# A change to a kernel

A Trainium2 kernel in raw Bass. Each change is traced through the code before it is run; then its result is given, and at the end why.

## The inputs

From the reference program:

~~~python
D_MODEL = 1024
BATCH = 1
SEQ = 256
DEPTH = 2
D_MIX = D_MODEL
D_POOL = D_MIX // 2
POOL_WINDOWS = (2, 4, 8, 16)
N_POOL_GROUPS = len(POOL_WINDOWS)
POOL_GROUP_DIM = D_POOL // N_POOL_GROUPS
D_ATTN = D_MIX - D_POOL
NA_HEAD_DIM = 32
NA_HEADS = D_ATTN // NA_HEAD_DIM
D_IN = D_POOL + 3 * D_ATTN
GRID_W = 64
NA_KH_MAX = 8
NA_KW = 16
D_FF = 4 * D_MODEL
N_EXPERTS = 8
TOP_K = 2
D_FF_EXPERT = (7 * D_MODEL) // 2
MOE_BLOCK = 256
RMS_EPS = 1e-6
N_DENSE = (DEPTH + 1) // 2
N_MOE = DEPTH // 2
kernel_name = 'hybrid_pool_natten_moe_encoder'
_drawn_inputs = setup_inputs
def setup_inputs(seed: int = 0) -> dict:
    key = jax.random.key(seed)
    ks = jax.random.split(key, 17)
    f32 = jnp.float32
    def nrm(k, shape, scale):
        return jax.random.normal(k, shape, f32) * scale
    def gain(k, shape):
        return 1.0 + 0.05 * jax.random.normal(k, shape, f32)
    return {
        'x': nrm(ks[0], (BATCH, SEQ, D_MODEL), 1.0),
        'mix_norm_pre': gain(ks[1], (DEPTH, D_MODEL)),
        'mix_norm_post': gain(ks[2], (DEPTH, D_MODEL)),
        'ffn_norm_pre': gain(ks[3], (DEPTH, D_MODEL)),
        'ffn_norm_post': gain(ks[4], (DEPTH, D_MODEL)),
        'w_in': nrm(ks[5], (DEPTH, D_MODEL, D_IN), D_MODEL ** -0.5),
        'pool_w': nrm(ks[6], (DEPTH, N_POOL_GROUPS, POOL_GROUP_DIM, POOL_GROUP_DIM), POOL_GROUP_DIM ** -0.5),
        'pool_scale': gain(ks[7], (DEPTH, D_POOL)),
        'na_rpb': nrm(ks[8], (DEPTH, NA_HEADS, 2 * NA_KH_MAX - 1, 2 * NA_KW - 1), 0.1),
        'w_out': nrm(ks[9], (DEPTH, D_MIX, D_MODEL), D_MIX ** -0.5),
        'dense_w_gate': nrm(ks[10], (N_DENSE, D_MODEL, D_FF), D_MODEL ** -0.5),
        'dense_w_up': nrm(ks[11], (N_DENSE, D_MODEL, D_FF), D_MODEL ** -0.5),
        'dense_w_down': nrm(ks[12], (N_DENSE, D_FF, D_MODEL), D_FF ** -0.5),
        'moe_router': nrm(ks[13], (N_MOE, D_MODEL, N_EXPERTS), D_MODEL ** -0.5),
        'moe_w_gate': nrm(ks[14], (N_MOE, N_EXPERTS, D_MODEL, D_FF_EXPERT), D_MODEL ** -0.5),
        'moe_w_up': nrm(ks[15], (N_MOE, N_EXPERTS, D_MODEL, D_FF_EXPERT), D_MODEL ** -0.5),
        'moe_w_down': nrm(ks[16], (N_MOE, N_EXPERTS, D_FF_EXPERT, D_MODEL), D_FF_EXPERT ** -0.5),
    }
def setup_inputs(seed=0):
    import zlib
    import numpy as np
    out = dict(_drawn_inputs(seed))
    spreads = {}
    factors = {}
    for name, (base, spread) in spreads.items():
        noise = np.random.default_rng([zlib.crc32(name.encode()), seed]).standard_normal(out[name].shape)
        drawn = base * np.exp(spread * noise) if base else spread * noise
        out[name] = __import__('jax').numpy.asarray(drawn.astype(out[name].dtype))
    for name, factor in factors.items():
        out[name] = (out[name] * factor).astype(out[name].dtype)
    return out
~~~

## The kernel

This version passes the check below. Parts that the changes do not touch are left out, as marked.

~~~python
from contextlib import ExitStack
import concourse.bass as bass
from concourse import mybir
from concourse.alu_op_type import AluOpType as ALU
ACT = mybir.ActivationFunctionType
AX = mybir.AxisListType
F32 = mybir.dt.float32
F32R = mybir.dt.float32r
I32 = mybir.dt.int32
P = 128
D = 1024
DT = D // P
S = 256
NT = S // P
DEPTH = 2
C4 = 512
# ... lines 17 to 76 left out
K_ID, K_TRI, K_ONE = 0, P, 2 * P
# ... lines 78 to 87 left out
K_SUM = K_EPS + 1
K_ALL = K_SUM + NE
def mixing_first_load(layer):
    return layer * (MIX_LOADS + DENSE_LOADS)
def hybrid_encoder(nc, x, mix_pre, mix_post, ffn_pre, ffn_post, w_in, pool_w, pool_scale, rpb,
                   w_out, d_gate, d_up, d_down, router, e_gate, e_up, e_down, consts, out):
    with ExitStack() as ctx:
        def sem(name):
            return ctx.enter_context(nc.semaphore(name))
# ... lines 97 to 111 left out
        kT = sb("kT", [P, 4, S])
# ... lines 113 to 131 left out
        cst = sb("cst", [P, K_ALL])
# ... lines 133 to 163 left out
        dhid_lo = sb("dhid_lo", [P, 4, S], F32R, over="kT")
# ... lines 165 to 175 left out
        ident = cst[:, K_ID:K_ID + P]
        tri = cst[:, K_TRI:K_TRI + P]
        ones = cst[:, K_ONE:K_ONE + P]
        iota = cst[:, K_IOTA:K_IOTA + P]
        key_off = cst[:, K_KEY:K_KEY + NE]
        item_rank = cst[:, K_RANK:K_RANK + NE]
        numbers = cst[:, K_EID:K_EID + NE]
        caps = cst[:, K_CAP:K_CAP + NE]
        quad_sum = cst[:, K_SUM:K_SUM + NE]
        mask = cst[:, K_MASK:K_MASK + 2 * WIN].rearrange("p (b j) -> p b j", b=2)
        edge = cst[:, K_EDGE:K_EDGE + 64].rearrange("p (g s e) -> p g s e", g=4, s=2)
        before = cst[:, K_LT:K_LT + 64].rearrange("p (e f) -> p e f", e=NE)
# ... lines 188 to 200 left out
            return views + [token_order(pd[:, b * C4 + m0 * P:b * C4 + m1 * P])]
        def probs(g):
            return (prob, prob_b)[g // 4][:, g % 2]
        def pt(k):
            t = pt01 if k < 2 else pt23
            return t[:, k % 2, :].rearrange("p (k m q) -> p k m q", k=2, m=4)
        def columns_half(ap, c):
            return ap.rearrange("p (t n) -> p t n", t=DT)[:, :, c * C2:(c + 1) * C2]
        def halves(seq, rows_first):
            out_ = []
            for c in range(2):
                n = 2 * seq + c
                src = ring[:, seq % RING, :]
                hi, lo = w_hi[:, n % STAGE, :], w_lo[:, n % STAGE, :]
                if rows_first:
                    out_.append((src[:, c * 8 * C2:(c + 1) * 8 * C2], hi, lo))
                else:
                    out_.append((columns_half(src, c), hi.rearrange("p (t n) -> p t n", t=DT),
                                 lo.rearrange("p (t n) -> p t n", t=DT)))
            return out_
        def rows_first(seq):
            j = seq % (MIX_LOADS + DENSE_LOADS)
            return 4 <= j < MIX_LOADS or (j >= MIX_LOADS and DENSE[j - MIX_LOADS][0] == "down")
        psum = ctx.enter_context(nc.psum_tensor("psum", [P, 8 * C4], F32))
        pa, pb, pc, pd = (psum[:, 2 * C4 * n:2 * C4 * (n + 1)] for n in range(4))
        half_landed = [sem(f"half_landed{i}") for i in range(2)]
        w_landed = [sem(f"w_landed{i}") for i in range(RING)]
        unit_landed = [sem(f"unit_landed{i}") for i in range(SLOTS)]
        unit_done = sem("unit_done")
        hi_ready = sem("hi_ready")
        first_hi = sem("first_hi")
# ... lines 232 to 237 stand in the diff
        gpre0_landed = sem("gpre0_landed")
        gpre_landed = sem("gpre_landed")
        gpost_landed = sem("gpost_landed")
        router_landed = sem("router_landed")
        rwords_landed = [[sem(f"rwords_landed{layer}_{i}") for i in range(4)] for layer in range(DEPTH)]
        bias_part = sem("bias_part")
        zeros_ready = sem("zeros_ready")
        eps_ready = sem("eps_ready")
        cols_tp = sem("cols_tp")
        cols_ready = sem("cols_ready")
        squares = sem("squares")
        rms_pre = sem("rms_pre")
        hs_ready = sem("hs_ready")
        hs_tp = sem("hs_tp")
        hT_hi_ready = sem("hT_hi_ready")
        hT_ready = sem("hT_ready")
        fill_act = sem("fill_act")
        fill_dve = sem("fill_dve")
        qk_done = sem("qk_done")
        scored = sem("scored")
        negmax_ready = sem("negmax_ready")
        exp_done = sem("exp_done")
        prob_ready = sem("prob_ready")
        turned = sem("turned")
        pt_ready = sem("pt_ready")
        pv_done = sem("pv_done")
        pool_step = sem("pool_step")
        delta_ready = sem("delta_ready")
        delta_dve_ready = sem("delta_dve_ready")
        pmix_done = sem("pmix_done")
# ... lines 268 to 284 left out
        count0_done = sem("count0_done")
# ... lines 286 to 318 left out
        def word_buffer(layer, quarter):
            return rwords[quarter % 2] if layer else words0[quarter]
        def load_rwords(eng, layer, quarter):
            n = 4 * layer + quarter
            first = layer * HEADS * RPB_H + 4 * quarter * RPB_H + 7 * RPB_R + RPB_R // 2 - 8
            if layer:
                eng.wait_ge(bias_part, 2 * (n - 1))
            for r in range(ROWS):
                at = first - RPB_R * r - (QC - 1)
                dst = word_buffer(layer, quarter)[QC * r:QC * (r + 1), :]
                if layer:
                    src = bass.AP(rpb.tensor, at, [[1, QC], [1, RW]])
                else:
                    src = bass.AP(rpb.tensor, at, [[1, QC], [RPB_H, 4], [1, SEEN]])
                    dst = dst.rearrange("p (h n) -> p h n", h=4)
                eng.dma_start(dst, src).then_inc(rwords_landed[layer][quarter], 16)
# ... lines 335 to 350 left out
            return slice(Q * j, Q * (j + 1))
        def bank(half, s):
            return (pa, pb, pc)[s][:, half * C4:half * C4 + FJ]
        def ready_count(i, half, s, groups):
            return i * BANKS + (half * TG + (TG if s == groups - 1 else s + 1))
        def bank_step(s, groups):
            return TG - s if s == groups - 1 else 1
        def bank_count(half, s, groups):
            return half * TG + s + 1 if groups == TG else (1, 3, 5)[2 * half + s]
        def count_step(half, s, groups):
            return 1 if groups == TG or half == s == 0 else 2
        def unit_slot(i, u):
            return SLOT_OF[i * UNITS + u] if isinstance(i, int) else u % EXTRA_SLOTS
        def unit_loads(i, u):
            if isinstance(i, int):
                return LOADS[i * UNITS + u]
            return (i - NE) * EXTRA_TURNS + (SLOT_OF.count(u % EXTRA_SLOTS) + u // EXTRA_SLOTS + 1)
        def ends(i):
            return i * 2 - 6
        gather_out = (pa[:, 0:DJ], pa[:, C4:C4 + DJ], pa[:, DJ:2 * DJ])
        down_out = (pd[:, 0:DJ], pd[:, C4:C4 + DJ], pd[:, DJ:2 * DJ])
        comb_out = (pb[:, 0:C4], pb[:, C4:2 * C4], pc[:, 0:C4], pc[:, C4:2 * C4])
        last_out = (pc[:, 0:C4], pc[:, C4:2 * C4], pd[:, 0:C4], pd[:, C4:2 * C4])
        end_out = ((pa[:, 0:DJ], pa[:, C4:C4 + DJ], pb[:, 0:DJ], pb[:, C4:C4 + DJ]),
                   (pc[:, 0:DJ], pc[:, C4:C4 + DJ], pd[:, 0:DJ], pd[:, C4:C4 + DJ]))
        def by_bank(ap):
            return ap.rearrange("p (b n) -> p b n", b=4)
        total = [psum[:, 4 * C4 * t:4 * C4 * (t + 1)].rearrange("p (b n) -> p b n", b=4)[:, :, 0:DJ] for t in range(NT)]
        block = ctx.enter_context(nc.Block())
        @block.sync
# ... lines 381 to 387 stand in the diff
                dst = ring[:, seq % RING, :].rearrange("p (t n) -> p t n", t=tiles)
                if seq < 2:
# ... lines 390 to 401 stand in the diff
                s0 = mixing_first_load(layer)
                wi, wo = by_tile(w_in[layer]), by_tile(w_out[layer])
                for j, c in enumerate((1, 2, 3, 0)):
                    load(s0 + j, wi[:, :, c * C4:(c + 1) * C4], DT)
                load(s0 + 4, wo[:, 4:8, :], 4)
                load(s0 + 5, wo[:, 0:4, :], 4)
                if layer == 0:
                    for j, (what, b) in enumerate(DENSE):
                        cut = slice(b * C4, (b + 1) * C4)
                        if what == "down":
                            load(MIX_LOADS + j, by_tile(d_down[0, cut]), 4)
                        else:
                            w = d_gate if what == "gate" else d_up
                            load(MIX_LOADS + j, by_tile(w[0])[:, :, cut], DT)
            def load_unit(i, expert, u):
                part, v = u // DT, u % DT
                if part == 2:
                    src = e_down[0, expert].rearrange("e (h p t) n -> p (e h) (t n)", h=2, p=P)
                    at = v % HALF_UNITS * UNIT
                    src = src[:, v // HALF_UNITS, at:at + UNIT]
                else:
                    src = (e_gate, e_up)[part][0, expert].rearrange("e (t p) n -> p (e t) n", p=P)[:, v, :]
                slot = unit_slot(i, u)
                sp.dma_start(units[slot][:, :], src).then_inc(unit_landed[slot], 16)
            zeroth = slice(0, 1)
            sp.wait_ge(scored, GROUPS * DEPTH)
            load_unit(0, zeroth, 0)
            sp.wait_ge(delta_dve_ready, DEPTH)
            load_unit(0, zeroth, 1)
            sp.wait_ge(pv_done, GROUPS * DEPTH)
            sp.wait_ge(delta_ready, 3 * DEPTH)
            for u in range(2, 5):
                sp.wait_ge(split_ready, 2 * (MOE0 - 4 + u))
                load_unit(0, zeroth, u)
            for u in range(5, 9):
                sp.wait_ge(half_done, MH - max(7 - u, 0))
                load_unit(0, zeroth, u)
            sp.wait_ge(rms_post, 2 * 3)
            load_unit(0, zeroth, 9)
            sp.wait_ge(h_parked, 16 * NT)
            sp.wait_ge(hs_ready, 2 * 4)
            load_unit(0, zeroth, 10)
            sp.wait_ge(logits_done, 1)
            load_unit(0, zeroth, 11)
            for u in range(SLOTS, UNITS):
                sp.wait_ge(unit_done, TAKEN[u] + 1)
                load_unit(0, zeroth, u)
            sp.wait_ge(order_ready, 1)
            for i in range(1, NE):
                expert = bass.ds(sp.value_load(order[0:1, i:i + 1], min_val=0, max_val=NE - 1), 1)
                for u in range(UNITS):
                    sp.wait_ge(unit_done, TAKEN[i * UNITS + u] + 1)
                    load_unit(i, expert, u)
            sp.wait_ge(unit_done, max(n for n in range(N_UNITS) if SLOT_OF[n] == H_SLOT) + 1)
            sp.dma_start(h[:, :, :], out[0].rearrange("(t p) n -> p t n", p=P)).then_inc(h_back, 16)
            sp.dma_start(gpost[:, :], ffn_post[1].partition_broadcast(P)).then_inc(gpost_back, 16)
            sp.wait_ge(plan_ready, 1)
            extra = sp.value_load(plan[0:1, 7:8], min_val=0, max_val=EXTRA)
            with sp.Fori(0, EXTRA) as n:
                with sp.If(n < extra):
                    expert = bass.ds(sp.value_load(plan[0:1, bass.ds(n, 1)], min_val=0, max_val=NE - 1), 1)
                    for u in range(UNITS):
                        sp.wait_ge(unit_done, (n + NE) * UNITS + max(u - EXTRA_SLOTS + 1, 0))
                        load_unit(n + NE, expert, u)
            for t in range(NT):
                sp.wait_ge(h_ready, 2 * 3 + t + 1)
                sp.dma_start(out[0, t * P:(t + 1) * P, :], h[:, t, :]).then_inc(out_landed, 16)
            sp.wait_ge(out_landed, 16 * NT)
        @block.gpsimd
        def _(pool):
# ... lines 472 to 485 left out
            def build_bias(layer):
                for quarter in range(4):
                    pool.wait_ge(rwords_landed[layer][quarter], 64)
                    for b in range(2):
                        at = word_buffer(layer, quarter)[:, 8 - 8 * b:]
# ... lines 491 to 493 left out
                        first = 8 * (quarter // 2) + quarter % 2
                        pool.tensor_tensor(biasv[:, first:first + 7:2, b], words, m, ALU.add).then_inc(bias_part, 1)
                    if layer and quarter < 2:
                        load_rwords(pool, layer, quarter + 2)
# ... lines 498 to 587 left out
            for layer in range(DEPTH):
                if layer:
                    pool.wait_ge(pmix_done, layer)
                else:
                    pool.wait_ge(cst_landed, 16)
# ... lines 593 to 607 left out
                if layer == 0:
                    load_gpre(2)
                    load_rwords(pool, 1, 0)
                    load_rwords(pool, 1, 1)
# ... lines 612 to 617 left out
        def _(pe):
            mm = pe.matmul
            def product(dst, still, moving, start, stop):
                mm(dst, still[0], moving[0], start=start, stop=False)
                mm(dst, still[0], moving[1], start=False, stop=False)
                return mm(dst, still[1], moving[0], start=False, stop=stop)
# ... lines 624 to 626 left out
            def open_half(n, dsts, half):
                w = [a.rearrange("p (t n) -> p t n", t=DT) for a in (w_hi[:, half % STAGE, :], w_lo[:, half % STAGE, :])]
                pe.wait_ge(hT_hi_ready, 4 * n + 4)
                for part in range(2):
# ... lines 631 to 634 left out
                    for f in range(2):
                        for dt in range(4 * part, 4 * part + 4):
                            mm(dsts[f], w[0][:, dt, f * P:(f + 1) * P], hT_hi[:, dt, :], start=part == f == dt == 0,
                               stop=False, skip_group_check=True)
                for kind, (k, tok) in ((1, (0, hT_lo)), (2, (1, hT_hi))):
                    if kind == 2:
                        pe.wait_ge(split_ready, half + 1)
                    for f in range(2):
                        for dt in range(DT):
                            if kind == 1 and f == 0 and dt % 4 == 0:
                                pe.wait_ge(hT_ready, 4 * n + 3 + dt // 4)
                            ins = mm(dsts[f], w[k][:, dt, f * P:(f + 1) * P], tok[:, dt, :],
                                     start=False, stop=kind == 2 and dt == DT - 1, skip_group_check=True)
                ins.then_inc(half_done, 1)
            def keep_busy(bank, still, moving, n):
                for _ in range(n):
                    mm(bank[:, 0:S], still, moving, start=True, stop=True)
            def transposes(n):
                for t in range(NT):
                    if n and t:
                        keep_busy(pd, ident, cst[:, 0:S], 9)
                    bank = (pc, pd)[t]
                    for dt in range(DT):
                        if dt == 0 and n + t:
                            pe.wait_ge(hs_half, 2 * n + t)
                        elif dt == (4 if n + t else 0):
                            pe.wait_ge(hs_ready, 2 * n + t + 1)
                        ins = pe.transpose(bank[:, dt * P:(dt + 1) * P], hs[:, t, dt * P:(dt + 1) * P], ident)
                        if dt % 4 == 3:
                            ins.then_inc(hs_tp, 1)
            def mixing(layer):
                h0 = 2 * mixing_first_load(layer)
                def fill(f, part):
                    if part == 0 and f >= 2:
                        wait_fill(pe, layer, f - 2)
                    parts = [w.rearrange("p (t n) -> p t n", t=DT) for w in split_half(h0 + f)]
                    dst = pc[:, (f % 2) * C4 + part * C2:(f % 2) * C4 + (part + 1) * C2]
                    for dt in range(DT):
                        tok = (hT_hi[:, dt, :], hT_lo[:, dt, :])
                        if f in (4, 5):
                            still = [a[:, part * P:(part + 1) * P] for a in tok]
                            moving = [w[:, dt, :] for w in parts]
                        else:
                            still = [w[:, dt, part * P:(part + 1) * P] for w in parts]
                            moving = tok
                        ins = product(dst, still, moving, dt == 0, dt == DT - 1)
                    if part == 1:
                        ins.then_inc(half_done, 1)
                def scores(g):
# ... lines 684 to 689 left out
                    for mi in range(2):
                        for ri in range(2):
# ... lines 692 to 694 left out
                            k = kT[rows32, m, :].rearrange("p (r c) -> p r c", r=ROWS)[:, :, WIN0 * b:WIN0 * b + WIN]
                            at = ri * C4 + mi * C2
                            ins = mm(pa[:, at:at + ROWS * WIN], q, k, start=True, stop=True)
                    ins.then_inc(qk_done, 1)
                def turn(g):
# ... lines 700 to 702 left out
                    for kt in range(2):
                        for m in range(4):
                            ins = pe.transpose(pb[:, kt * C4 + m * P:kt * C4 + (m + 1) * P],
                                               probs(g)[:, m, 2 * kt:2 * kt + 2, :].rearrange("p i j -> p (i j)"),
                                               ident)
                    ins.then_inc(turned, 1)
                def values(pair):
# ... lines 710 to 713 left out
                    for mi in range(2):
                        m = 2 * mp + mi
                        for kt in range(2):
                            for rho in range(4):
                                c = (4 * m + rho) * HD
                                probs = pt((2 * pair + rho // 2) % 4)[:, kt, 2 * (rho % 2) + mi, :]
                                ins = mm(pd[HD * rho:HD * (rho + 1), b * C4 + m * P:b * C4 + (m + 1) * P],
                                         vv[:, kt, c:c + HD], probs, start=kt == 0, stop=kt == 1)
                    ins.then_inc(pv_done, 2)
                def project_part(half, et, t, src):
# ... lines 724 to 726 left out
                    for j in range(2):
                        ins = product((pa, pb)[t][:, j * C4:(j + 1) * C4], still,
# ... lines 729 to 739 left out
                def project_last(src):
                    def step(half, et, t, j):
# ... lines 742 to 744 left out
                        return product((pa, pb)[t][:, j * C4:(j + 1) * C4], [a[:, e, t * P:(t + 1) * P] for a in src], w,
# ... lines 746 to 758 left out
                if layer == 0:
                    pe.wait_ge(rows_landed, 16)
                    pe.transpose(pb[:, 0:8], rows[:, :], ident[0:8, 0:8]).then_inc(cols_tp, 1)
                for f in range(4):
# ... lines 763 to 765 left out
                    fill(f, 0)
                    if f == 3:
                        scores(0)
                    fill(f, 1)
                pe.wait_ge(cols_ready, 1)
                for g in range(GROUPS):
                    if g < 7:
                        scores(g + 1)
                    fill(4 + g // 2, g % 2)
# ... lines 775 to 788 left out
                for g in range(4):
                    ins = mm(pc[:, g * S:(g + 1) * S], poolw[:, g, :], delta[:, g, :], start=True, stop=True)
# ... lines 791 to 795 left out
            def dense():
                h0 = 2 * MIX_LOADS
                def down(j, b, c, f, t, n):
# ... lines 799 to 801 left out
                    return product((pa, pb)[t][:, n * C4:(n + 1) * C4], still, w, b == c == f == 0,
# ... lines 803 to 823 left out
                            pe.wait_ge(dhid_ready, 2 * b + c + 1)
                            for t in range(NT):
                                for f in range(2):
                                    for n in range(2):
                                        ins = down(j, b, c, f, t, n)
                        else:
                            parts = [w.rearrange("p (t n) -> p t n", t=DT) for w in split_half(h0 + 2 * j + c)]
                            if b:
                                pe.wait_ge(dsilu_ready if what == "gate" else dprod_ready, 2 * (b - 1) + c + 1)
                            bank = (pc if what == "gate" else pd)[:, c * C4:(c + 1) * C4]
                            if (j, c) == (0, 0):
                                open_half(1, (bank[:, 0:S], bank[:, S:2 * S]), h0)
                                continue
                            for f in range(2):
                                for dt in range(DT):
                                    ins = product(bank[:, f * S:(f + 1) * S], [w[:, dt, f * P:(f + 1) * P] for w in parts],
                                                  (hT_hi[:, dt, :], hT_lo[:, dt, :]), dt == 0, dt == DT - 1)
                        ins.then_inc(half_done, 1)
            def routing():
                pe.wait_ge(router_landed, 16)
                pe.wait_ge(hT_hi_ready, 4 * 3 + 2)
                for half in range(2):
                    if half:
                        pe.wait_ge(hT_ready, 4 * 3 + 2)
                    for j in range(4):
                        dt = 4 * half + j
                        ins = mm(pb[quad(j), 0:S], router_sb[:, dt, :], hT_full[:, dt, :], start=half == 0, stop=half == 1)
                ins.then_inc(logits_done, 1)
                pe.wait_ge(lgT_ready, 1)
                for t in range(NT):
                    ins = mm(pa[:, t * NE:(t + 1) * NE], lgT[:, t * P:(t + 1) * P], quad_sum, start=True, stop=True)
# ... lines 855 to 863 stand in the diff
                mm(pb[:, C4:C4 + NE], tri, sel[:, 0], start=True, stop=True)
                mm(pb[:, C4 + NE:C4 + 2 * NE], ones, sel[:, 0], start=True, stop=False)
                mm(pb[:, C4 + NE:C4 + 2 * NE], tri, sel[:, 1], start=False, stop=True)
                mm(pb[:, C4 + 2 * NE:C4 + 3 * NE], ones, sel[:, 0], start=True, stop=False)
                mm(pb[:, C4 + 2 * NE:C4 + 3 * NE], ones, sel[:, 1], start=False, stop=True).then_inc(count_done, 1)
            def gather(i, groups):
                pe.wait_ge(pick_ready, i + 1)
                for s in range(groups):
                    for t in range(NT):
                        for j in range(4):
                            blocks = hs[:, t, :].rearrange("p (b j a) -> p b j a", j=4, a=Q)[:, :, j, :]
                            ins = mm(gather_out[s][quad(j)], pick[:, t, Q * s:Q * (s + 1)], blocks,
                                     start=t == 0, stop=t == NT - 1)
                ins.then_inc(gather_done, 1)
            def combine(i, groups, outs):
                pe.wait_ge(y_act, i + 1)
                pe.wait_ge(spread_ready, i + 1)
                for t in range(NT):
                    for s in range(groups):
                        for j in range(4):
                            ins = mm(outs[j][:, t * DJ:(t + 1) * DJ], spread[quad(j), t, s, :], y[quad(j), s, :],
                                     start=s == 0, stop=s == groups - 1)
                ins.then_inc(comb_done, 1)
            def combine_end(i, groups):
                pe.wait_ge(y_act, i + 1)
                pe.wait_ge(spread_ready, i + 1)
                for t in range(NT):
                    if t:
                        for j in range(2, 4):
                            mm(end_out[t][j], ident, facc[:, t, j * DJ:(j + 1) * DJ], start=True, stop=False,
                               skip_group_check=True)
                    for s in range(groups):
                        for j in range(4):
                            ins = mm(end_out[t][j], spread[quad(j), t, s, :], y[quad(j), s, :],
                                     start=False, stop=s == groups - 1, skip_group_check=True)
                    ins.then_inc(comb_done, 1)
            def sum_so_far(i):
                pe.wait_ge(facc_done, ends(i))
                for t in range(NT):
                    for j in range(4 - 2 * t):
                        mm(end_out[t][j], ident, facc[:, t, j * DJ:(j + 1) * DJ], start=True, stop=False,
                           skip_group_check=True)
            def turn_picks(i, groups, bank):
                pe.wait_ge(pickw_ready, i + 1)
                for t in range(NT):
                    for s in range(groups):
                        ins = pe.transpose(bank[:, t * C4 + s * P:t * C4 + (s + 1) * P], pickw[:, t, s * P:(s + 1) * P],
                                           ident)
                ins.then_inc(spread_tp, 1)
            def expert_item(i, groups, before, after, first=False, last=False, extra=False):
                def landed(u):
                    pe.wait_ge(unit_landed[unit_slot(i, u)], unit_loads(i, u) * 16)
                def project_tokens(dt, u, half, s):
                    w = units[unit_slot(i, u)]
                    for j in range(4):
                        at = half * FH + j * FJ
                        ins = mm(bank(half, s)[quad(j)], xT[:, s, dt, :], w[:, at:at + FJ],
                                 start=dt == 0, stop=dt == DT - 1)
                    return ins
                def project_hidden(half, u, tiles, s):
                    for t in tiles:
                        for j in range(4):
                            at = t * D + j * DJ
                            w = units[unit_slot(i, u + at // UNIT)][:, at % UNIT:at % UNIT + DJ]
                            ins = mm(down_out[s][quad(j)], e[:, half, s, t, :], w, start=half == t == 0 and s != 2,
                                     stop=half == 1 and t == FT - 1, skip_group_check=s == 2)
# ... lines 930 to 960 left out
                    ins.then_inc(unit_done, 1)
                if not first:
                    pe.wait_ge(y_act, i)
                for v in range(0, DT, 2):
                    half, u = v // HALF_UNITS, 2 * DT + v
                    h0 = 2 * DT + half * HALF_UNITS
                    row = 7 * (v % HALF_UNITS) // 2
                    landed(u)
                    for s in range(groups):
                        if v % HALF_UNITS == 0:
                            pe.wait_ge(e_ready, ready_count(i, half, s, groups))
                        project_hidden(half, h0, range(row, row + 3), s)
                    if v == HALF_UNITS:
                        if not (first or last or extra):
                            combine(i - 1, before, comb_out)
                        if not last:
                            turn_picks(i, groups, pa)
                        if last or extra:
                            pe.wait_ge(spread_ready, i + 1)
                            sum_so_far(i)
                    landed(u + 1)
                    for s in range(groups):
                        ins = project_hidden(half, h0, range(row + 3, row + 4), s)
                    ins.then_inc(unit_done, 1)
                    if v == HALF_UNITS and not (last or extra):
                        pe.wait_ge(spread_ready, i + 1)
                        gather(i + 1, after)
                    for s in range(groups):
                        ins = project_hidden(half, h0, range(row + 4, row + 7), s)
                    ins.then_inc(unit_done, 1)
                if last or extra:
# ... lines 992 to 999 stand in the diff
            transposes(2)
            mixing(1)
            transposes(3)
            routing()
            for i in range(NE):
                g = [ITEM_CAP[n] // Q for n in (max(i - 1, 0), i)] + [ITEM_CAP[i + 1] // Q if i + 1 < NE else TG]
                expert_item(i, g[1], g[0], g[2], first=i == 0, last=i == NE - 1)
            extra = pe.value_load(plan[0:1, 7:8], min_val=0, max_val=EXTRA)
            with pe.Fori(0, EXTRA) as n:
                with pe.If(n < extra):
                    expert_item(n + NE, TG, TG, TG, extra=True)
        @block.scalar
        def _(act):
            counts = {"split": 0, "squares": 0}
            def split_to(n):
                while counts["split"] < n:
                    k = counts["split"]
                    seq, c = k // 2, k % 2
                    if seq < 2 and c == 0:
                        act.wait_ge(half_landed[seq], 16)
                    elif c == 0 or seq < 2:
                        act.wait_ge(w_landed[seq % RING], 16 * (seq // RING + 1))
                    if k >= STAGE:
                        act.wait_ge(half_done, k - STAGE + 1)
                    src, hi, _ = halves(seq, rows_first(seq))[c]
                    act.activation(hi, src, ACT.Copy).then_inc(hi_ready, 1)
                    counts["split"] += 1
            def root(s):
                return act.activation(s, s, ACT.Sqrt, scale=1.0 / D, bias=st[:, 40:41])
            def rms(dst, src, c):
                counts["squares"] += 1
# ... lines 1031 to 1034 left out
            def first_norm():
# ... lines 1036 to 1043 left out
                for k in range(2):
                    act.wait_ge(hs_tp, k + 1)
                    act.activation(hT_hi[:, 4 * k:4 * k + 4, 0:P], pc[:, k * C4:(k + 1) * C4].rearrange(
                        "p (a n) -> p a n", a=4), ACT.Copy).then_inc(hT_hi_ready, 1)
# ... lines 1048 to 1052 left out
            def tokens_hi(n, t, k):
                act.wait_ge(hs_tp, 4 * n + 2 * t + k + 1)
                dst = (hT_full if n == 3 else hT_hi)[:, 4 * k:4 * k + 4, t * P:(t + 1) * P]
                act.activation(dst, (pc, pd)[t][:, k * C4:(k + 1) * C4].rearrange("p (a n) -> p a n", a=4),
                               ACT.Copy).then_inc(hT_hi_ready, 1)
# ... lines 1058 to 1064 left out
            def norm_pair(n, value):
# ... lines 1066 to 1068 left out
                for t in range(NT):
                    post, pre = 8 + 2 * n + t, 2 * (n + 1) + t
                    for j in range(2):
# ... lines 1072 to 1075 left out
                        square(pt23[:, t, j * C4:(j + 1) * C4], (pa, pb)[t][:, j * C4:(j + 1) * C4], post + 16 * (1 - j))
# ... lines 1077 to 1092 left out
                    act.wait_ge(gained, t + 1)
                    rms(by_bank(pt23[:, t, :]), total[t], 14 + t).then_inc(rms_post, 1)
            def mixing(layer):
                h0 = 2 * mixing_first_load(layer)
                def fill_q():
                    act.wait_ge(half_done, h0 + 1)
                    for m in range(2):
                        dst = qT[:, m, :].rearrange("p (b r c) -> p r b c", b=2, r=ROWS)
                        ins = act.activation(dst, query_order(pc[:, m * S:(m + 1) * S]), ACT.Copy, scale=-HD ** -0.5)
                    ins.then_inc(fill_act, 1)
                def fill(f, dst):
                    act.wait_ge(half_done, h0 + f + 1)
                    src = pc[:, (f % 2) * C4:(f % 2 + 1) * C4]
                    act.activation(dst, src.rearrange("p (a n) -> p a n", a=2), ACT.Copy).then_inc(fill_act, 1)
                def exps(g):
                    b = g // 4
                    act.wait_ge(negmax_ready, GROUPS * layer + g + 1)
                    for m in range(4):
                        p = probs(g)[:, m, :, WIN0 * b:WIN0 * b + WIN]
                        ins = act.activation(p, p, ACT.Exp, scale=-1.0, bias=negmax[:, g % 2, m:m + 1],
                                             accum_out=sums[:, g % 2, m:m + 1])
                    ins.then_inc(exp_done, 1)
                def probs_out(g):
                    act.wait_ge(turned, GROUPS * layer + g + 1)
                    if g >= 4:
                        act.wait_ge(pv_done, GROUPS * layer + g - 3)
                    act.activation((pt01 if g % 4 < 2 else pt23)[:, g % 2, :], pb[:, :], ACT.Copy).then_inc(pt_ready, 1)
                def heads(part, pairs):
                    act.wait_ge(pv_done, GROUPS * layer + pairs)
                    hi, _, src = heads_out(part)
                    act.activation(hi, src, ACT.Copy).then_inc(yaT_hi_ready, 1)
# ... lines 1124 to 1131 stand in the diff
                    if g == 0:
                        fill(3, kT[:, 2:4, :])
                    if g:
                        probs_out(g - 1)
                    if g == 7:
                        act.wait_ge(half_done, h0 + 8)
                        heads(0, 4)
                        heads(1, 6)
                    if g == 2:
                        fill(4, vv[:, :, 0:C2])
                    if g == 6:
                        fill(6, uT[:, 0:2, POOL_PAD:POOL_PAD + S])
                    if g % 2 and g < 7:
                        split_to(h0 + 7 + g // 2)
                probs_out(7)
                split_to(h0 + 11)
                heads(2, 8)
                if layer == 0:
                    act.wait_ge(cols_ready, 1)
                act.wait_ge(pmix_done, layer + 1)
                for g in range(4):
                    c = 4 * layer + g
                    ins = act.activation(ypT_hi[:, g, :], pc[:, g * S:(g + 1) * S], ACT.Copy, scale=cols[:, c:c + 1])
                ins.then_inc(ypT_hi_ready, 1)
                split_to(h0 + 13 if layer == 0 else h0 + 12)
            def dense():
                h0 = 2 * MIX_LOADS
                for j, (what, b) in enumerate(DENSE):
                    for c in range(2):
                        k = h0 + 2 * j + c
# ... lines 1162 to 1180 left out
            def expert_item(i, groups, first=False, last=False, extra=False):
# ... lines 1182 to 1191 left out
                if not last:
                    spread_in(i, groups, pa, None if first else ends(i) - 1 if extra else i)
# ... lines 1194 to 1220 left out
        def _(dve):
# ... lines 1222 to 1234 left out
                src, hi, lo = halves(k // 2, rows_first(k // 2))[k % 2]
                if rows_first(k // 2):
                    cut = (slice(None), slice(part * 4 * C2, (part + 1) * 4 * C2))
                else:
                    cut = (slice(None), slice(part * 4, (part + 1) * 4))
                dve.wait_ge(hi_ready, k + 1)
                ins = dve.tensor_tensor(lo[cut], src[cut], hi[cut].bitcast(F32), ALU.subtract)
                if part:
                    ins.then_inc(split_ready, 1)
                    counts["split"] += 1
            def rms_inverse(c):
                link(dve.reciprocal(st[:, c:c + 1], st[:, c:c + 1]))
            def first_norm():
                dve.wait_ge(gpre0_landed, 16)
                for t in range(NT):
                    dve.wait_ge(rms_pre, t + 1)
                    rms_inverse(t)
                    if t == 0:
                        dve.scalar_tensor_tensor(out=hs[:, t, :], in0=h[:, t, :], scalar=st[:, t:t + 1],
                                                 in1=gpre[:, :], op0=ALU.mult, op1=ALU.mult).then_inc(hs_ready, 1)
                        continue
                    for j in range(2):
                        cut = slice(j * C4, (j + 1) * C4)
                        dve.scalar_tensor_tensor(out=hs[:, t, cut], in0=h[:, t, cut], scalar=st[:, t:t + 1],
                                                 in1=gpre[:, cut], op0=ALU.mult, op1=ALU.mult).then_inc(
                            (hs_half, hs_ready)[j], 1)
                def part(t, k):
                    return (slice(None), slice(4 * k, 4 * k + 4), slice(t * P, (t + 1) * P))
                def turned(t, k):
                    return (pc, pd)[t][:, k * C4:(k + 1) * C4].rearrange("p (a n) -> p a n", a=4)
# ... lines 1265 to 1276 stand in the diff
            def tokens_lo(n, t, k):
                part = (slice(None), slice(4 * k, 4 * k + 4), slice(t * P, (t + 1) * P))
                src = (pc, pd)[t][:, k * C4:(k + 1) * C4].rearrange("p (a n) -> p a n", a=4)
                if n == 3:
                    dve.wait_ge(hs_tp, 4 * n + 2 * t + k + 1)
                    dve.tensor_copy(hT_full[part], src).then_inc(hT_ready, 1)
                    return
                dve.wait_ge(hT_hi_ready, 4 * n + 2 * t + k + 1)
                dve.tensor_tensor(hT_lo[part], src, hT_hi[part].bitcast(F32), ALU.subtract).then_inc(hT_ready, 1)
            def residual_part(t, j, c):
                cut = slice(j * C4, (j + 1) * C4)
                return dve.scalar_tensor_tensor(out=h[:, t, cut], in0=hs[:, t, cut], scalar=st[:, c:c + 1],
                                                in1=h[:, t, cut], op0=ALU.mult, op1=ALU.add)
            def mean_and_eps(c):
                s = st[:, 16 + c:17 + c]
                dve.tensor_scalar(s, s, 1.0 / D, EPS, ALU.mult, ALU.add).then_inc(sum_ready, 1)
            def norm_pair(n, value):
                dve.wait_ge(gpost_landed, 16 * (n + 1))
                dve.wait_ge(gpre_landed, 16 * (n + 1))
                for t in range(NT):
                    post, pre = 8 + 2 * n + t, 2 * (n + 1) + t
                    base = 2 + 8 * n + 4 * t
                    for j in range(2):
                        cut = slice(j * C4, (j + 1) * C4)
                        dve.wait_ge(squares, base + j + 1)
                        if j == 0:
                            mean_and_eps(post)
                        ins = dve.tensor_tensor(hs[:, t, cut], (pa, pb)[t][:, cut], gpost[:, cut], ALU.mult)
                    link(ins)
                    dve.wait_ge(rms_post, 2 * n + t + 1)
                    rms_inverse(post)
# ... lines 1308 to 1335 left out
            def mixing(layer):
# ... lines 1337 to 1343 left out
                def fill(f, dst):
                    dve.wait_ge(half_done, h0 + f + 1)
                    dve.tensor_copy(dst, pc[:, C4:2 * C4].rearrange("p (a n) -> p a n", a=2)).then_inc(fill_dve, 1)
                def add_bias(g):
# ... lines 1348 to 1354 left out
                    sc = pa[:, :].rearrange("p (m n) -> p m n", m=4)[:, :, 0:ROWS * WIN].rearrange(
# ... lines 1356 to 1378 left out
                for g in range(GROUPS):
# ... lines 1380 to 1382 left out
                    if g == 4:
                        fill(5, vv[:, :, C2:C4])
                heads(0)
                heads(1)
                fill(7, uT[:, 2:4, POOL_PAD:POOL_PAD + S])
# ... lines 1388 to 1415 left out
            def routing():
# ... lines 1417 to 1429 left out
                link(dve.tensor_copy(lg, pa[:, 0:16]))
                above, rank0, sel0, cnt0 = f(240, 16), f(68, 2), f(70, 2), f(72, 2)
                link(dve.tensor_tensor(te(above), te(lg), te(lg)[:, :, 0:1].broadcast_to([P, NT, NE]), ALU.is_gt))
                link(dve.tensor_reduce(rank0, te(above), AX.X, ALU.add))
                dve.tensor_scalar(sel0, rank0, 1.5, None, ALU.is_lt).then_inc(sel0_ready, 1)
                other = te(lg).unsqueeze(2).broadcast_to([P, NT, NE, NE])
                own = te(lg).unsqueeze(3).broadcast_to([P, NT, NE, NE])
                lower = before.unsqueeze(1).broadcast_to([P, NT, NE, NE])
# ... lines 1438 to 1443 left out
                dve.wait_ge(count0_done, 1)
                dve.tensor_copy(cnt0, pa[:, C4:C4 + 2]).then_inc(cur_ready, 1)
                dve.wait_ge(cur_ready, 1)
                for t in range(NT):
                    ins = dve.tensor_scalar(pick[:, t, :], iota[:, 0:CAP], cnt0[:, t:t + 1], sel0[:, t:t + 1],
# ... lines 1449 to 1571 left out
def shape_constants():
    import numpy as np
    c = np.zeros((P, K_ALL), np.float32)
    p = np.arange(P)
    c[:, K_ID:K_ID + P] = np.eye(P)
# ... lines 1577 to 1599 left out
def kernel(**inputs):
# ... lines 1601 to 1609 left out
    consts = shape_constants()
    arrays["in_consts"] = consts
    args.append(nc.dram_tensor("in_consts", consts.shape, F32, kind="ExternalInput").ap())
# ... lines 1613 to 1616 left out
~~~

## The check

Each version is built for the chip and then run in the instruction-level simulator with its race detector on. The run must end, and the outputs must be finite and agree with the reference within bounds. A version can fail by a data race, a semaphore race, a deadlock, NaN or inf, wrong values, a read of memory that it has not written, or a refusal by the build. The simulator fills memory that was never written with NaN and refuses most reads of bytes that still belong to an earlier tile.

## Change 1, to the kernel above

~~~diff
--- before.py
+++ after.py
@@ -232,6 +232,7 @@
         split_ready = sem("split_ready")
         half_done = sem("half_done")
         cst_landed = sem("cst_landed")
+        ident_landed = sem("ident_landed")
         x_landed = sem("x_landed")
         rows_landed = sem("rows_landed")
         poolw_landed = sem("poolw_landed")
@@ -381,7 +382,7 @@
         def _(sp):
             sp.dma_start(h[:, :, :], x[0].rearrange("(t p) n -> p t n", p=P)).then_inc(x_landed, 16)
             sp.dma_start(gpre[:, :], mix_pre[0].partition_broadcast(P)).then_inc(gpre0_landed, 16)
-            sp.dma_start(cst[:, :], consts).then_inc(cst_landed, 16)
+            sp.dma_start(ident, consts[:, K_ID:K_ID + P]).then_inc(ident_landed, 16)
             def load(seq, src, tiles):
                 if seq >= RING:
                     sp.wait_ge(split_ready, 2 * (seq - RING) + 2)
@@ -390,12 +391,15 @@
                     sp.dma_start(dst[:, :, 0:C2], src[:, :, 0:C2]).then_inc(half_landed[seq], 16)
                     dst, src = dst[:, :, C2:C4], src[:, :, C2:C4]
                 if seq == 1:
-                    for quarter in range(2):
-                        load_rwords(sp, 0, quarter)
+                    load_rwords(sp, 0, 0)
                 sp.dma_start(dst, src).then_inc(w_landed[seq % RING], 16)
+                if seq == 0:
+                    sp.dma_start(cst[:, P:K_ALL], consts[:, P:K_ALL]).then_inc(cst_landed, 16)
                 if seq == 1:
-                    for quarter in range(2, 4):
-                        load_rwords(sp, 0, quarter)
+                    load_rwords(sp, 0, 1)
+                if seq == 2:
+                    load_rwords(sp, 0, 2)
+                    load_rwords(sp, 0, 3)
             def by_tile(w):
                 return w.rearrange("(t p) n -> p t n", p=P)
             for layer in range(DEPTH):
@@ -855,9 +859,9 @@
                 ins.then_inc(logits_tp, 1)
                 pe.wait_ge(sel0_ready, 1)
                 sel0 = rt[:, 70:72]
-                mm(pa[:, C4:C4 + 1], tri, sel0[:, 0:1], start=True, stop=True)
-                mm(pa[:, C4 + 1:C4 + 2], ones, sel0[:, 0:1], start=True, stop=False)
-                mm(pa[:, C4 + 1:C4 + 2], tri, sel0[:, 1:2], start=False, stop=True).then_inc(count0_done, 1)
+                mm(pa[:, C4:C4 + 2], tri, sel0, start=True, stop=False, skip_group_check=True)
+                mm(pa[:, C4 + 1:C4 + 2], ones, sel0[:, 0:1], start=False, stop=True, skip_group_check=True).then_inc(
+                    count0_done, 1)
                 gather(0, TG)
                 pe.wait_ge(sel_ready, 1)
                 sel = rt[:, 16:32].rearrange("p (t e) -> p t e", t=NT)
@@ -992,8 +996,9 @@
                     combine_end(i, groups)
             pe.wait_ge(zeros_ready, 1)
             keep_busy(pd, win_a[:, 0:P], win_a[:, 0:S], 14)
+            pe.wait_ge(ident_landed, 16)
+            transposes(0)
             pe.wait_ge(cst_landed, 16)
-            transposes(0)
             mixing(0)
             transposes(1)
             dense()
@@ -1124,8 +1129,11 @@
                 split_to(h0 + 3)
                 act.preload_act_table(ACT.Exp)
                 fill_q()
+                if layer == 0:
+                    fill(2, kT[:, 0:2, :])
                 split_to(h0 + 5)
-                fill(2, kT[:, 0:2, :])
+                if layer:
+                    fill(2, kT[:, 0:2, :])
                 split_to(h0 + 6)
                 for g in range(GROUPS):
                     exps(g)
@@ -1265,12 +1273,11 @@
                 def lower(t, k):
                     dve.tensor_tensor(hT_lo[part(t, k)], turned(t, k), hT_hi[part(t, k)].bitcast(F32),
                                       ALU.subtract).then_inc(hT_ready, 1)
-                dve.wait_ge(hT_hi_ready, 1)
-                lower(0, 0)
                 for k in range(2):
                     dve.wait_ge(hs_tp, 2 + k + 1)
                     dve.tensor_copy(hT_hi[part(1, k)], turned(1, k)).then_inc(hT_hi_ready, 1)
                 dve.wait_ge(hT_hi_ready, 4)
+                lower(0, 0)
                 lower(0, 1)
                 for k in range(2):
                     lower(1, k)
~~~

### Trace

1. The diff, in order.
- New semaphore `ident_landed`.
- SP's first constants DMA now fills `cst[:, 0:128]` only, on `ident_landed`.
- `load`: `cst[:, P:K_ALL]` goes out after seq 0's second half, on `cst_landed`. The `rwords` quarters of layer 0 move to: 0 before seq 1's second half, 1 after it, 2 and 3 after seq 2.
- PE routing: the prefix counts in `pa[:, C4:C4+2]` become two matmuls instead of three.
- PE start: `transposes(0)` runs after `ident_landed`, with the `cst_landed` wait behind it.
- ACT mixing: for layer 0, `fill(2, kT[:, 0:2, :])` moves ahead of `split_to(h0 + 5)`.
- DVE `first_norm`: `lower(0, 0)` goes behind the wait for 4, and its wait `hT_hi_ready >= 1` is removed.

2. Do the two DMAs cover all of `cst`? `K_ID, K_TRI, K_ONE = 0, P, 2 * P`, so `ident` is columns 0 to 127, and `cst[:, P:K_ALL]` holds tri, ones, iota, mask and the rest. They are disjoint and complete. Each semaphore receives one 16, and each wait is for 16, the full completion count that the Trainium skill's page on DMA bandwidth and descriptors requires. Both sides are SBUF and DRAM slices with 128 partitions as dim 0, so they are legal.

3. Who reads `cst`, and under which semaphore? `transposes(0)` reads `hs` and `ident`. Its `keep_busy(pd, ident, cst[:, 0:S], 9)` stands under `if n and t`, so n = 0 never reads columns 128 to 255. The warm-up before it reads `win_a` under `zeros_ready`. After it PE waits for `cst_landed`, so tri, ones and `quad_sum` in later PE work are ordered. `pe.transpose(pb[:, 0:8], rows[:, :], ident[0:8, 0:8])` comes after both waits.

4. Readers on other engines: Pool waits `cst_landed` 16 and then reads mask in `build_bias`; that is in the second DMA. DVE reads `iota` and `before` in `routing`. The order there runs through PE: PE waited for `cst_landed` before `mixing(0)`, and DVE waits on PE's later increments. What was lost is only the order through `hs_tp` 1 to 4. ACT's printed `first_norm` lines and DVE's `first_norm` read `st`, `h`, `gpre`, `hT_hi`, `pc` and `pd`, none of them in `cst`; `root` takes its bias from `st[:, 40:41]`. A Pool read of `ident` would rest on `cst_landed`, the semaphore of the other DMA. Some Pool lines are left out; none printed reads it.

5. Can SP block before the second constants DMA? The path is `load(0, ...)`, where `seq >= RING` is false, then a half, then the other half, then `cst`. No wait precedes it, so PE's and Pool's waits are met.

6. The `rwords` counts. `load_rwords` issues ROWS DMAs of 16 to `rwords_landed[0][quarter]`, and Pool waits for 64 on each quarter's own semaphore. Quarters 0, 1, 2 and 3 each still go out once: seq 0, 1, 2 occur only in layer 0, as `s0 + j` grows. With `layer` 0 there is no `bias_part` wait. If RING were 2, `load(2)` would wait on `split_ready` 2, which depends on seq 0's halves, not on the bias. `words0[quarter]` is a separate buffer per quarter. Its overlays are not printed, but Pool still reads only after 64.

7. Is the new order of `w_landed` harmful? Seq 1 has `half_landed[1]` 16 and `w_landed[1]` 16, each from one DMA. ACT waits for exactly those for k = 2 and k = 3. Nothing changed in value.

8. ACT's moved fill, run for layer 0 with h0 = 0. After `split_to(3)` the hi parts of halves 0, 1, 2 are issued. `fill_q` waits `half_done` 1 and makes `fill_act` 1. `fill(2)` waits `half_done` 3. Could PE need something that ACT now issues later? PE's half 2 needs `split_ready` 3, that is DVE's lo of k = 2 under `hi_ready >= 3`, which is already issued. It also needs the pc bank of f = 0, released by `fill_q` through `wait_fill(pe, layer, 0)`. PE reaches half 2 after half 1, whose hi is also there. Hi of halves 3 and 4 is needed only for f = 3 onward.

9. Could DVE stand in the way there? `dve.wait_ge(hi_ready, k + 1)` goes through k in order, so lo of 2 precedes any wait on hi of 3. DVE's fill of f = 1 waits `half_done` 2, which PE gives before half 2. The exact mixing order on DVE is left out; with in-order k no printed wait forms a cycle. Increments of `fill_act` keep their order: q, 2, 3. `hi_ready` counts are untouched too.

10. Does `fill(2)` collide in PSUM? It reads bank f % 2 = 0 of `pc` while PE may write f = 3 into bank 1. PE's f = 4 returns to bank 0 only after `wait_fill(pe, layer, 2)`. The target `kT[:, 0:2, :]` is shared with `dhid_lo`, but dense comes later. `scores(0)` still comes at f = 3, and its wait lines are left out, on counts that do not move.

11. DVE `first_norm`. The removed wait was `hT_hi_ready >= 1`, which covered only `lower(0, 0)`. Now: `hs_tp` 3, copy of `pd` bank 0; `hs_tp` 4, copy of bank 1; wait `hT_hi_ready` 4 (ACT two, DVE two, so all are needed); then `lower` (0,0), (0,1), (1,0), (1,1). `hT_ready` still means the same parts at 1, 2, 3, 4. PE's `open_half` waits 3 and then 4 for `hT_ready`, and 4 for hi.

12. Is there a loop through the delayed `lower(0, 0)`? PE's `transposes(0)` at t = 1 waits on `hs_half` 1 and `hs_ready` 2, both from DVE's earlier instructions, and writes `pd`, not `pc`. `hs_tp` 3 and 4 thus come without `hT_ready`. `pc` must survive until `lower(0, 1)`, which was already behind the wait for 4, so a protection through `hT_ready` 3 and 4 still holds for bank 0 at `hT_ready` 1. With everything at 4, ACT has also finished reading `pc`.

13. The counts matmuls. Old: column 0 = tri'·sel0[0]; column 1 = ones'·sel0[0] + tri'·sel0[1]. New: the first writes tri'·sel0[0] and tri'·sel0[1] with `start=True`; the second adds ones'·sel0[0] to column 1 with `start=False`. By the Trainium skill's PSUM page, the first clears the bank's bits and sets both columns, so the second accumulates on column 1. Values are small integers in fp32, equal to before. Shapes: moving [128, 2] and output [128, 2]; both legal.

14. Does column 0 staying without a `stop` matter? The same page says `last_mm` has no observable effect. Both calls carry `skip_group_check=True`, and the closing `stop=True` lands in the same bank. The following `gather(0, TG)` starts new groups in `pa[:, C4:]` only after `pick_ready`, and DVE copies `cnt0` after `count0_done` 1, which sits on the last matmul; PE writes complete in order. How the group checker treats an unstopped column is not stated by the Trainium skill, a residual doubt.

15. Weighing: no fault emerges. The riskiest new access is PE's read of `ident` ahead of the rest of `cst`; `pe.wait_ge(ident_landed, 16)` closes it, with `if n and t` keeping the wide read away. Next is the unstopped column 0, covered by the skip flags, and then unseen readers of `cst` that leaned on `hs_tp`. The forecast is that the version passes.

Verdict before the run: it passes the check (chance of passing: 86 in 100).

### Result

The version failed with a data race.

~~~text
PsumBankConflict: PSUM bank conflict (core 0): PE WRITE(psum) and the earlier DVE READ(psum) both use PSUM bank 4, partitions 0-31, and nothing orders them: the earlier instruction is DVE instruction #12 and engine PE is only synchronized with DVE instructions through #11.
Prior Instruction I-12884 : DVE TensorTensor wait:S[hT_hi_ready]>=4 out=[dt.float32r@hT_lo_68_set:[[2048, 128], [256, 4], [1, 128]]] in=[dt.float32@psum_set+2048:[[4096, 128], [1, 512]], dt.float32@hT_hi_67_set:[[2048, 128], [256, 4], [1, 128]]] op=AluOpType.subtract  update:S[hT_ready]++1
Current Instruction I-1736 :  PE Matmult wait:S[first_hi]>=1 out=[dt.float32@psum_set+2048:[[4096, 128], [1, 256]]] in=[dt.float32r@hT_hi_67_set:[[2048, 128], [1, 256]], dt.float32r@w_hi_55_set:[[6144, 128], [1, 128]]] start_tensor_calc=True stop_tensor_calc=False tile_size=(128, 128) tile_position=(0, 0) 
~~~

## Trying a fix

The message names a PE matmul, I-1736, that writes PSUM bank 4 while DVE's subtract, I-12884, DVE instruction #12, may still read it. Offset 2048 is the start of `pc`, and the wait `hT_hi_ready >= 4` with `hT_ready` marks `lower(0, 0)`. `open_half(0, ...)` starts its high products after `hT_hi_ready` 4 and `first_hi` 1; its `hT_ready` wait for 3 comes only at kind 1. Before the change, `lower(0, 0)` preceded both DVE copies that complete the 4, so that wait covered the read. Moving it behind them removed the cover, leaving PE at #11; step 12 relied on a wait that comes after the first write. PE must wait for `hT_ready` 1 before that write. Placed in `open_half`, this keeps the new DVE order.

~~~diff
--- before.py
+++ after.py
@@ -632,4 +632,6 @@
                 w = [a.rearrange("p (t n) -> p t n", t=DT) for a in (w_hi[:, half % STAGE, :], w_lo[:, half % STAGE, :])]
                 pe.wait_ge(hT_hi_ready, 4 * n + 4)
+                if n == 0:
+                    pe.wait_ge(hT_ready, 1)
                 for part in range(2):
                     if half == part == 0:
~~~

The first `hT_ready` increment belongs to `lower(0, 0)`, so its read of bank 4 ends before PE writes there. That subtract needs only `hT_hi_ready` 4, which PE has already awaited, so no cycle arises. Bank 5 is read by `lower(0, 1)`, and the next half comes after the waits for 3 and 4. The remaining risk is a later fault that this one hid, such as the column without a stop in routing or an unprinted reader of `cst`. Chance of passing: 85 in 100.

The patched version passed the check.

The run confirms that a PE wait for `hT_ready` 1 removes the conflict and that no second fault shows; the patched version was not run on a chip. The patch cures the fault and keeps every part of the change. It gives up the overlap of PE's first products with `lower(0, 0)`, which is the conflict itself. The call of `open_half(0, ...)` stands in left-out lines: that its first write goes to bank 4 is known from the message, while the try's account of bank 5 rests on lines that are not printed and on the passing run. Another place is DVE: `lower(0, 0)` between the two copies, with a wait for `hT_hi_ready` 1 ahead of both.

## Why change 1 failed

A matmul with `start=True` overwrites its output, and no other engine may use that PSUM bank and quadrant at the same time, so PE needs an order behind every earlier read there, not only behind the writes of its operands. Before the change that order was a by-product: DVE's two `tensor_copy` increments of `hT_hi_ready` came after the read.

A chip could meet this fault too. By the Trainium skill's PSUM page, a TensorE write and a VectorE read of one bank and quadrant at once raise `PSUM_COLLISION`, with wrong data read. If PE gets there first, `hT_lo` is computed from overwritten values.

The trace in hindsight. Step 12 is wrong: "a protection through `hT_ready` 3 and 4 still holds for bank 0 at `hT_ready` 1". It assumed that PE's first write to `pc` follows an `hT_ready` wait. In `open_half`, the matmuls of the first loop come before the printed `hT_ready` wait.

Step 12 also carried the safety of `lower(0, 1)` over to `lower(0, 0)`, although they read different banks.

Step 11 said the removed wait "covered only `lower(0, 0)`" and counted the parts of `hT_ready`. It noted PE's wait of "4 for hi" but never asked which DVE reads those increments had implied. The moved instruction changed the meaning of `hT_hi_ready` 4, not of `hT_ready`. Step 15's "no fault emerges" falls with step 12; it named the read of `ident` as the riskiest new access and passed over the moved read of `pc`.

Step 14's doubt about the unstopped column concerned no reported fault; the two-matmul form also stands in the patched version, which passed.

To carry over. When a PSUM read moves behind an increment on its own engine, list every engine that waits on that increment and find its first access, above all a write, to the same bank and quadrant. If that is another engine, the two conflict unless something else orders them. The read loses the order that the increment gave it, even if every count keeps its value.
